# A change to a kernel

A Trainium2 kernel in raw Bass. Each change is traced through the code before it is run; then its result is given, and at the end why.

## The inputs

From the reference program:

~~~python
D_MODEL = 1024
BATCH = 1
SEQ = 256
DEPTH = 2
DEC_BATCH = 8
DEC_SEQ = 1
PAST_LEN = 2048
PAGE_SIZE = 128
MIX_WIDTH = D_MODEL
HG_WIDTH = 3 * D_MODEL // 8
HG_DK = 64
HG_DV = 64
HG_HEADS = HG_WIDTH // HG_DV
RET_WIDTH = 3 * D_MODEL // 8
RET_DV = 64
RET_HEADS = RET_WIDTH // RET_DV
RET_DK = RET_DV // 2
RET_QK = RET_HEADS * RET_DK
S5_WIDTH = MIX_WIDTH - HG_WIDTH - RET_WIDTH
S5_GROUP = 16
S5_GROUPS = S5_WIDTH // S5_GROUP
S5_STATE = 64
D_FF = 4 * D_MODEL
IN_WIDTH = 4 * HG_WIDTH + 2 * RET_QK + 2 * RET_WIDTH + S5_WIDTH
CHUNK = 16
ROPE_BASE = 10000.0
EPS = 1e-5
ALPHA = (2.0 * DEPTH) ** 0.25
BETA = (8.0 * DEPTH) ** -0.25
kernel_name = "hymba_hgrn2_retnet_s5_deepnorm_step"
~~~

The reference program's inputs, by name, type and shape:

~~~text
x_prompt: float32 [1, 256, 1024]
x_sample: float32 [8, 1, 1024]
state_hgrn: float32 [2, 8, 6, 64, 64]
state_ret: float32 [2, 8, 6, 32, 64]
state_s5_re: float32 [2, 8, 16, 64]
state_s5_im: float32 [2, 8, 16, 64]
w_in: float32 [2, 1024, 2944]
hgrn_lb_logits: float32 [2, 384]
hgrn_norm_w: float32 [2, 64]
ret_norm_w: float32 [2, 384]
s5_log_dt: float32 [2, 16]
s5_a_re: float32 [2, 16, 64]
s5_a_im: float32 [2, 16, 64]
s5_b_re: float32 [2, 16, 64, 16]
s5_b_im: float32 [2, 16, 64, 16]
s5_c_re: float32 [2, 16, 16, 64]
s5_c_im: float32 [2, 16, 16, 64]
s5_d: float32 [2, 256]
s5_glu_w: float32 [2, 256, 256]
s5_glu_b: float32 [2, 256]
w_out: float32 [2, 1024, 1024]
ln1_w: float32 [2, 1024]
ln1_b: float32 [2, 1024]
w_up: float32 [2, 1024, 4096]
w_down: float32 [2, 4096, 1024]
ln2_w: float32 [2, 1024]
ln2_b: float32 [2, 1024]
~~~

## The kernel

This version passes the check below. Parts that the changes do not touch are left out, as marked.

~~~python
from contextlib import ExitStack
import numpy as np
import concourse.bass as bass
from concourse import mybir
ALU = mybir.AluOpType
ACT = mybir.ActivationFunctionType
F32 = mybir.dt.float32
F32R = mybir.dt.float32r
U8 = mybir.dt.uint8
DEPTH = 2
D_MODEL = 1024
SEQ = 256
NSAMP = 8
PAST_LEN = 2048
T = SEQ + NSAMP
KT = D_MODEL // 128
HEADS = 6
DV = 64
HG_FT = HEADS * DV // 128
# ... lines 20 to 36 left out
DOWN_B = UP_B + FF_TILES // 2
N_CHUNKS = DOWN_B + 2 * KT
# ... lines 39 to 52 left out
N_TILES = tile_index(N_CHUNKS - 1) + 1
# ... lines 54 to 65 left out
    _at += _n
N_CV = _at
MATS = 512 + 512 + 512 + 512
PLAN = [{c: [] for c in range(N_CHUNKS)} for _ in range(DEPTH)]
def _plan(step, *names, layers=range(DEPTH)):
    for layer in layers:
# ... lines 72 to 77 stand in the diff
FIRST_UNITS = 10
ROT_AT = 4
_plan(10, *[("s5_tab_in", 0, _t) for _t in range(4)], layers=(0,))
_plan(11, *[("s5_tab_near", 0, _h) for _h in range(2)], layers=(0,))
for _l in range(DEPTH):
    _plan(S5_FROM[_l], ("s5_sel",), layers=(_l,))
    _plan(S5_FROM[_l] + 1, ("s5_in", 0), layers=(_l,))
    _plan(S5_FROM[_l] + 2, ("s5_in", 1), layers=(_l,))
# ... lines 86 to 95 stand in the diff
    _plan((18, 10)[_l], ("glu", 0), ("glu", 1), layers=(_l,))
    _plan(15 + _s, ("hg_far", 0), ("hg_far", 1), layers=(_l,))
    _plan(16, ("tr_rk", 0), ("tr_rk", 1), ("ret_score", 0), ("ret_score", 1), layers=(_l,))
    _plan(16 + _s, ("tr_hkd", 0), ("tr_hkd", 1), layers=(_l,))
    _plan(17, ("ret_score", 2), ("ret_score", 3), layers=(_l,))
    _plan(18, ("tr_rv_sample",), ("tr_rk_sample",), ("tr_rv", 0), ("tr_rv", 1), ("ret_score", 4), ("ret_score", 5), layers=(_l,))
    _plan(17 + _s, ("hg_o_sample",), ("hg_o", 0), ("hg_o", 1), ("hg_o", 2), ("hg_state",), layers=(_l,))
    _plan(19 + _s, ("hg_ms",), layers=(_l,))
    if _l:
        _plan(21, ("hg_rs", 0), ("hg_rs", 1), ("hg_rs", 2), layers=(_l,))
_plan(20, ("ret_kv", 0), ("ret_kv", 1), ("ret_o", 0), ("ret_o", 1), ("ret_o", 2), ("ret_state",))
_plan(21, ("ret_o_sample",))
_plan(22, ("ret_mu", 0), ("ret_mu", 1), ("ret_mu", 2))
_plan(22, ("hg_rs", 0), ("hg_rs", 1), ("hg_rs", 2), layers=(0,))
_plan(OUT0, ("ret_var",), ("ret_rs", 0), ("ret_rs", 1), ("ret_rs", 2))
for _k in range(KT - 2):
    _plan(OUT0 + _k + 2, ("ln_mu_part", 0, _k))
    _plan(DOWN_B + 2 * _k + 3, ("ln_mu_part", 1, _k))
_plan(UP_A - 1, ("ln1_mu",), ("ln1_var",))
for _l in range(DEPTH - 1):
# ... lines 116 to 122 stand in the diff
for _at in UNIT_ORDER:
    if _at[1][0] not in BY_ROW_TILE:
        UNITS_DONE[_at] = len(UNITS_DONE) + 1
MIX_BANKS = 4
BLOCK = 32
PACKED_LEVELS = 5
def build(nc, xT, weights, vectors, matrices, constants, level_masks, state_hg, state_rt, state_s5,
          y_out, hg_p_out, rt_p_out, s5_p_out, hg_s_out, rt_s_out, s5_s_out):
    with ExitStack() as ctx:
        def sb(name, shape, dt=F32):
            return ctx.enter_context(nc.sbuf_tensor(name, shape, dt))
        def sem(name):
            return ctx.enter_context(nc.semaphore(name))
# ... lines 136 to 147 left out
        masks = sb("masks", [128, PACKED_LEVELS, BLOCK], U8)
# ... lines 149 to 160 left out
        near_packed = sb("near_packed", [128, 2, 2 * HG_FT, BLOCK])
        V_tok = sb("V_tok", [128, 2, 2, 384])
        head_sd = sb("head_sd", [128, 2, 3, HEADS])
        with ExitStack() as mixers:
            def msb(name, shape, dt=F32):
                return mixers.enter_context(nc.sbuf_tensor(name, shape, dt))
            scratch = msb("scratch", [128, 8448])
            Kg = msb("Kg", [128, HG_FT, T])
            Qg = msb("Qg", [128, HG_FT, T])
# ... lines 170 to 174 left out
            late = msb("late", [128, 5760])
        with ExitStack() as mlp:
            def fsb(name, shape, dt=F32):
                return mlp.enter_context(nc.sbuf_tensor(name, shape, dt))
            h_high = fsb("h_high", [128, FF_HALF, T], F32R)
            h_low = fsb("h_low", [128, FF_HALF, T], F32R)
            relu = fsb("relu", [128, 2, T])
            h_full = fsb("h_full", [128, 2, T])
        def flat(a, b):
            return scratch[:, a:b]
# ... lines 185 to 191 stand in the diff
        P1, P2, P3 = flat(0, 512), flat(512, 1024), flat(1024, 1536)
        U_step = flat(1536, 2048).rearrange("p (q s k) -> p q s k", q=4, s=2)
        s5_end = flat(2048, 3072).rearrange("p (r j k) -> p r j k", r=2, j=S5_TILES)
        s5tmp = flat(0, 256).rearrange("p (i r j t) -> p i r j t", i=2, r=2, j=S5_TILES)
        U_wide = flat(8192, 8256).rearrange("p (h q t) -> p h q t", h=2, q=4)
        kt_hg = flat(0, 768).rearrange("p (a b) -> p a b", a=2)
# ... lines 198 to 201 left out
        kdec = [flat(3840 + 1536 * i, 4608 + 1536 * i).rearrange("p (a b) -> p a b", a=3) for i in range(2)]
# ... lines 203 to 244 left out
        unit_done = sem("unit_done")
        unit_free = [sem(f"unit_free{i}") for i in range(MIX_BANKS)]
        level_done = [sem(f"level_done{h}") for h in range(2)]
        far_done = [sem(f"far_done{h}") for h in range(2)]
        score_done = [sem(f"score_done{h}") for h in range(2)]
        y5_done, y5_free = sem("y5_done"), sem("y5_free")
# ... lines 251 to 285 left out
        first_ready = sem("first_ready")
# ... lines 287 to 292 left out
        s5end_ready = sem("s5end_ready")
        xss_ready = sem("xss_ready")
        q_ready = sem("q_ready")
        dec_ready = sem("dec_ready")
# ... lines 297 to 310 left out
        lnc_ready = sem("lnc_ready")
        lns_ready = sem("lns_ready")
        ln_ready = sem("ln_ready")
        hfull_ready = sem("hfull_ready")
        h_ready = sem("h_ready")
# ... lines 316 to 322 stand in the diff
            return UNIT_AT[l, name]
        def wait_unit(eng, l, name):
            if name[0] == "hg_level":
                r, h = name[1:]
                eng.wait_ge(level_done[h], 7 * l + r + 1)
            elif name[0] == "hg_far":
                eng.wait_ge(far_done[name[1]], l + 1)
            elif name[0] == "ret_score":
                eng.wait_ge(score_done[name[1] % 2], 3 * l + name[1] // 2 + 1)
            else:
                eng.wait_ge(unit_done, UNITS_DONE[l, name])
        def bank(l, name):
            return mix_bank[unit_index(l, name) % MIX_BANKS]
        def unit_freed(l, name):
            return unit_free[unit_index(l, name) % MIX_BANKS]
        def need(eng, s, n):
            if n > 0:
                eng.wait_ge(s, n)
        def wait_low(eng, n):
            eng.wait_ge(low_ready, n + 1)
        def dense_tile(eng, l, c):
            eng.wait_ge(chunk_done, l * N_CHUNKS + c + 1)
            g = l * N_TILES + tile_index(c)
            return stream_bank[g % STREAM_BANKS][:, 0:T], tile_free[g % STREAM_BANKS]
        block = ctx.enter_context(nc.Block())
        @block.sync
        def _(sp):
            sp.dma_start(vecs[:, :, :], vectors).then_inc(vecs_loaded, 16)
            for n in range(DEPTH * N_CHUNKS):
# ... lines 352 to 355 left out
                sp.dma_start(w_raw[:, n % RAW_SLOTS, :], weights[n // N_CHUNKS, n % N_CHUNKS]).then_inc(raw_loaded[n % RAW_SLOTS], 16)
# ... lines 357 to 359 left out
        @block.gpsimd
        def _(pool):
            def load_states(l):
                pool.dma_start(S_hg[:, :, :, :], state_hg[l]).then_inc(states_loaded, 16)
                pool.dma_start(S_rt[:, :, :, :], state_rt[l]).then_inc(states_loaded, 16)
            def own_block(l, i):
                pool.wait_ge(vs_ready, 2 * l + i // 3 + 1)
                if i == 0:
                    pool.wait_ge(y5_done, l + 1)
# ... lines 369 to 379 stand in the diff
            pool.dma_start(consts[:, a:a + n], constants[:, a:a + n]).then_inc(steps_loaded, 16)
            pool.memset(s5_near[:, :, :], 0.0).then_inc(cleared, 1)
            pool.memset(near_packed[:, :, :, :], 0.0).then_inc(cleared, 1)
            pool.memset(near[:, :, :, :, :], 0.0).then_inc(cleared, 1)
            pool.memset(st_p[:, :, :], 0.0).then_inc(cleared, 1)
# ... lines 385 to 391 left out
            for l in range(DEPTH):
# ... lines 393 to 395 left out
                else:
                    pool.wait_ge(chunk_done, l * N_CHUNKS)
                    pool.memset(level_space, 0.0).then_inc(cleared, 1)
                for k in range(N_IN):
                    if k > 2:
                        pool.wait_ge(chunk_done, l * N_CHUNKS + k - 2)
# ... lines 402 to 430 left out
        @block.tensor
        def _(pe):
            def unit(l, name):
                g = unit_index(l, name)
                need(pe, unit_free[g % MIX_BANKS], g // MIX_BANKS)
                return mix_bank[g % MIX_BANKS]
            def s5_tab_in(l, u):
# ... lines 438 to 440 left out
                b = unit(l, u)
# ... lines 442 to 444 left out
                mm.then_inc(unit_done, 1)
            def s5_tab_near(l, u):
                lx, h = u[1:]
                pe.wait_ge(pow_ready, 2 * lx + 1)
                b = unit(l, u)
                for jj in range(4):
                    j = 4 * h + jj
                    for r in range(2):
                        for i in range(S5_STEP):
                            o = b[32 * i:32 * i + 32, 128 * jj + 32 * i:128 * jj + 128]
                            mm = pe.matmul(o, BT_s5[:, r, j, :], tab_out[:, r, j, 0:S5_STEP - i, :].rearrange("p d c -> p (d c)"),
                                           start=(r == 0), stop=(r == 1), tile_position=(0, 32 * i))
                mm.then_inc(unit_done, 1)
            def s5_sel(l, u):
                pe.wait_ge(u_ready, 2 * l + 2)
                b = unit(l, u)
                for q in range(4):
                    for i in range(S5_STEP):
                        mm = pe.matmul(b[32 * i:32 * i + 32, 128 * q:128 * q + 128].rearrange("p (s k) -> p s k", s=2), ident[:, 32 * q:32 * q + 32],
                                       U[:, :, i:SEQ:S5_STEP], start=True, stop=True, tile_position=(0, 32 * i))
                mm.then_inc(unit_done, 1)
            def s5_in(l, u):
# ... lines 467 to 470 left out
                b = unit(l, u)
# ... lines 472 to 475 left out
                mm.then_inc(unit_done, 1)
            def s5_in_sample(l, u):
                pe.wait_ge(mats_loaded, 16 * (l + 1))
                pe.wait_ge(uwide_ready, l + 1)
                b = unit(l, u)
                for r in range(2):
                    for h in range(2):
                        at = 64 * r + 32 * h
# ... lines 484 to 492 stand in the diff
                            pe.matmul(o, s5_near[:, 4 * s + q, 32 * t:32 * t + 32], U_step[:, q, s, :], start=True, stop=False, tile_position=(0, 32 * q))
                        for r in range(2):
                            for q in range(4):
# ... lines 496 to 502 stand in the diff
                for j in range(8):
                    q = 32 * (j % 4)
                    o = b[q:q + 32, 8 * (j // 4):8 * (j // 4) + 8]
                    pe.matmul(o, C_s5[:, j, 0, :], s5xs[:, 0, j, :], start=True, stop=False, tile_position=(0, q))
                    mm = pe.matmul(o, Cs[:, j, :], s5xs[:, 1, j, :], start=False, stop=True, tile_position=(0, q))
                mm.then_inc(unit_done, 1)
            def transposes(l, u, src, rows, cols):
                b = unit(l, u)
                for i in range(src.shape[1]):
                    mm = pe.transpose(b[0:rows, 128 * i:128 * i + 128], src[:, i, cols], ident)
                mm.then_inc(unit_done, 1)
            def token_tile(t):
                return slice(128 * t, 128 * t + 128)
            sample = slice(SEQ, T)
# ... lines 517 to 526 left out
            def tr_hk_sample(l, u):
                pe.wait_ge(gate_ready, 9 * l + 9)
                transposes(l, u, Kg, NSAMP, sample)
            def tr_rk_sample(l, u):
                transposes(l, u, KR, NSAMP, sample)
            def tr_rk(l, u):
                pe.wait_ge(ret_ready, 2 * l + 2)
                transposes(l, u, KR, 128, token_tile(u[1]))
# ... lines 535 to 547 stand in the diff
                kd, qd = kdec[r % 2], qdec[r % 2]
                for f in range(3):
                    for t in range(2):
                        for i in range(4 if r < PACKED_LEVELS else 2 if r == 5 else 1):
                            to = BLOCK * i if r < PACKED_LEVELS else 64 * i
                            left = slice(128 * t + to, 128 * t + to + n)
# ... lines 554 to 568 stand in the diff
                if u[1]:
                    return
                pe.wait_ge(dec_ready, 9 * l + 8)
                banks = [unit(l, ("hg_far", h)) for h in range(2)]
                for f in range(3):
                    for h in range(2):
                        mm = pe.matmul(banks[h][:, 128 * f:128 * f + 128], kdec[1][64 * h:64 * h + 64, f, 0:128],
                                       qdec[1][64 * h:64 * h + 64, f, 128:256], start=True, stop=True, tile_position=(64 * h, 0))
                        if f == 2:
                            mm.then_inc(far_done[h], 1)
            def hg_state(l, u):
                pe.wait_ge(kt_ready, 2 * l + 2)
                b = unit(l, u)
                for ft in range(3):
                    for t in range(2):
                        for h in (2 * ft, 2 * ft + 1):
                            mm = pe.matmul(b[64 * (h % 2):64 * (h % 2) + 64, 64 * ft:64 * ft + 64], kt_hg[:, t, 64 * h:64 * h + 64],
                                           V_tok[:, t, 0, 64 * h:64 * h + 64], start=(t == 0), stop=(t == 1), tile_position=(0, 64 * (h % 2)))
                mm.then_inc(unit_done, 1)
            def hg_kv(l, u):
                ft = u[1]
                pe.wait_ge(ks_ready, 2 * l + 1)
                pe.wait_ge(vown_ready, 6 * l + ft + 1)
# ... lines 592 to 598 stand in the diff
                pe.wait_ge(ks_ready, 2 * l + 2)
                b = unit(l, u)
# ... lines 601 to 615 stand in the diff
                if ft == 0:
                    pe.wait_ge(near_top_ready, 10 * l + 10)
                    pe.wait_ge(far_ready, 2 * l + 2)
                    pe.wait_ge(vtok_ready, 4 * l + 2)
                b = unit(l, u)
                halves = [(h, b[64 * h:64 * h + 64, :], slice(128 * ft + 64 * h, 128 * ft + 64 * h + 64)) for h in range(2)]
                for h, o, hc in halves:
                    pe.matmul(o[:, 0:128], V_tok[:, 0, 0, hc], near[:, h, ft, 0, :], start=True, stop=True, tile_position=(0, 64 * h))
                for h, o, hc in halves:
                    pe.matmul(o[:, 128:256], V_tok[:, 0, 0, hc], far[:, h, ft, :], start=True, stop=False, tile_position=(0, 64 * h))
                for h, o, hc in halves:
                    mm = pe.matmul(o[:, 128:256], V_tok[:, 1, 0, hc], near[:, h, ft, 1, :], start=False, stop=True, tile_position=(0, 64 * h))
                mm.then_inc(unit_done, 1)
            def hg_o_sample(l, u):
                pe.wait_ge(qshg_ready, l + 1)
                b = unit(l, u)
# ... lines 632 to 635 left out
                mm.then_inc(unit_done, 1)
            def ret_o_sample(l, u):
                pe.wait_ge(qsrt_ready, l + 1)
                b = unit(l, u)
# ... lines 640 to 643 left out
                mm.then_inc(unit_done, 1)
            def ret_score(l, u):
# ... lines 646 to 648 left out
                pair = [(h, unit(l, ("ret_score", h))) for h in (u[1], u[1] + 1)]
                for h, b in pair:
                    q, i = 32 * (h % 4), h // 4
                    pe.matmul(b[:, 0:256], KR[q:q + 32, i, 0:128], QR[q:q + 32, i, 0:256], start=True, stop=True, tile_position=(q, 0))
                for h, b in pair:
                    q, i = 32 * (h % 4), h // 4
                    pe.matmul(b[:, 256:384], KR[q:q + 32, i, 128:256], QR[q:q + 32, i, 128:256], start=True, stop=True,
                              tile_position=(q, 0)).then_inc(score_done[h % 2], 1)
            def ret_state(l, u):
                pe.wait_ge(ktr_ready, 2 * l + 2)
                pe.wait_ge(vtok_ready, 4 * l + 4)
                b = unit(l, u)
                for heads in ((0, 1, 2, 3), (4, 5)):
                    for t in range(2):
                        for h in heads:
                            q, i = 32 * (h % 4), h // 4
                            mm = pe.matmul(b[q:q + 32, 64 * i:64 * i + 64], kt_rt[:, t, 32 * h:32 * h + 32], V_tok[:, t, 1, 64 * h:64 * h + 64],
                                           start=(t == 0), stop=(t == 1), tile_position=(0, q))
                mm.then_inc(unit_done, 1)
            def ret_o(l, u):
# ... lines 669 to 671 left out
                b = unit(l, u)
                halves = [(h, 64 * (h % 2), b[64 * (h % 2):64 * (h % 2) + 64, :], slice(64 * h, 64 * h + 64)) for h in (2 * ft, 2 * ft + 1)]
                for h, at, o, hc in halves:
                    pe.matmul(o[:, 0:128], V_tok[:, 0, 1, hc], RS[:, h, 0:128], start=True, stop=True, tile_position=(0, at))
                for h, at, o, hc in halves:
                    pe.matmul(o[:, 128:256], V_tok[:, 0, 1, hc], RS[:, h, 128:256], start=True, stop=False, tile_position=(0, at))
                for h, at, o, hc in halves:
                    mm = pe.matmul(o[:, 128:256], V_tok[:, 1, 1, hc], RS[:, h, 256:384], start=False, stop=True, tile_position=(0, at))
                mm.then_inc(unit_done, 1)
            def glu(l, u):
                pe.wait_ge(gelu_done, l + 1)
                b = unit(l, u)
                for k in range(2):
                    mm = pe.matmul(b[:, 0:T], glu_w[:, k, 128 * u[1]:128 * u[1] + 128], Y[:, k, :], start=(k == 0), stop=(k == 1))
                mm.then_inc(unit_done, 1)
            def head_mean(l, u, src):
                b = unit(l, u)
                pe.matmul(b[:, 0:T], cv("head_mean"), src, start=True, stop=True).then_inc(unit_done, 1)
            def head_power(l, u, w):
                b = unit(l, u)
# ... lines 692 to 694 left out
                mm.then_inc(unit_done, 1)
            def head_spread(l, u, w):
                b = unit(l, u)
                for t, n in enumerate((128, 128, NSAMP)):
                    for h in range(2):
                        one = 2 * u[1] + h
                        mm = pe.matmul(b[64 * h:64 * h + 64, 128 * t:128 * t + n], head_sd[0:n, w, t, one:one + 1].broadcast_to([n, 64]), ident[0:n, 0:n],
                                       start=True, stop=True, tile_position=(0, 64 * h))
                mm.then_inc(unit_done, 1)
# ... lines 704 to 718 left out
            def ln_mu_part(l, u):
                w, k = u[1:]
                b = unit(l, (f"ln{w + 1}_mu",)) if k == 0 else bank(l, (f"ln{w + 1}_mu",))
                pe.wait_ge(res_ready, 16 * l + 8 * w + k + 1)
                pe.matmul(b[:, 0:T], cv("model_mean"), (X1, X)[w][:, k, :], start=(k == 0), stop=False)
            def model_mean(l, u, w, ready, src):
                mean = ready is res_ready
                b = bank(l, u) if mean else unit(l, u)
                for k in range(KT - 2 if mean else 0, KT):
                    pe.wait_ge(ready, 16 * l + 8 * w + k + 1)
                    mm = pe.matmul(b[:, 0:T], cv("model_mean"), src[:, k, :], start=(k == 0), stop=(k == KT - 1))
                mm.then_inc(unit_done, 1)
            def ln1_mu(l, u):
                model_mean(l, u, 0, res_ready, X1)
            def ln1_var(l, u):
                model_mean(l, u, 0, lnsq_ready, sq)
            def ln2_mu(l, u):
                model_mean(l, u, 1, res_ready, X)
            def ln2_var(l, u):
# ... lines 738 to 744 stand in the diff
                n = l * N_CHUNKS + c
                g = l * N_TILES + tile_index(c)
                bnk = stream_bank[g % STREAM_BANKS]
                first = c < DOWN_A or (UP_B <= c < DOWN_B) or (c - DOWN_A) % 2 == 0
                last = c < DOWN_A or (UP_B <= c < DOWN_B) or (c - DOWN_A) % 2 == 1
                if kks[0] == 0:
                    if first:
                        need(pe, tile_free[g % STREAM_BANKS], g // STREAM_BANKS)
                    wait_low(pe, n)
                down = DOWN_A <= c < UP_B or c >= DOWN_B
                for kk in kks:
# ... lines 756 to 765 left out
                    blk = slice(128 * k % CHUNK, 128 * k % CHUNK + 128)
# ... lines 767 to 772 left out
            for l in range(DEPTH):
                for c in range(N_CHUNKS):
                    if c == OUT0:
                        dense(l, OUT0, range(0, 5))
                        dense(l, OUT0 + 1, range(0, 5))
                        for u in PLAN[l][c]:
# ... lines 779 to 786 left out
                    for u in PLAN[l][c]:
                        units[u[0]](l, u)
        @block.scalar
        def _(act):
            def tile(l, c):
                return dense_tile(act, l, c)
            def got(l, name):
                wait_unit(act, l, name)
                return bank(l, name), unit_freed(l, name)
            def copied(s, n, freed):
                act.wait_ge(s, n)
                act.sem_inc(freed, 1)
            def split_high(n):
                if n >= DEPTH * N_CHUNKS:
# ... lines 801 to 813 left out
            def table_copies(l, lx, part):
# ... lines 815 to 819 left out
                else:
                    for h in range(2):
                        b, fu = got(l, ("s5_tab_near", lx, h))
                        bv = b[:, :].rearrange("p (j n) -> p j n", j=4)
                        for i in range(S5_STEP):
                            rows = slice(32 * i, 32 * i + 32)
                            act.activation(s5_near[rows, 4 * h:4 * h + 4, 32 * i:128], bv[rows, :, 32 * i:128], ACT.Copy).then_inc(tab_ready, 1)
                        copied(tab_ready, 12 * lx + 4 * h + 8, fu)
            def near_top(l, r):
                n = 32 if r == 5 else 64
                for h in range(2):
                    b, fu = got(l, ("hg_level", r, h))
# ... lines 832 to 835 left out
            def near_unpack(l):
                act.wait_ge(near_ready, 10 * l + 10)
                for i in range(4):
                    rows = slice(BLOCK * i, BLOCK * i + BLOCK)
                    act.activation(near[rows, :, :, :, BLOCK * i:BLOCK * i + BLOCK],
                                   near_packed[rows, :, :, :].rearrange("p h (f t) c -> p h f t c", t=2), ACT.Copy).then_inc(near_top_ready, 1)
# ... lines 842 to 844 left out
            def mixer_work(l, c):
                if HF < c <= HF + 3:
# ... lines 847 to 855 left out
                    act.activation(Kg[:, i, :], sig_n[:, i, :], ACT.Copy, scale=one_lb).then_inc(gate_ready, 1)
                elif HQ < c <= HQ + 3:
                    i = c - 1 - HQ
                    p, fr = tile(l, HQ + i)
                    act.activation(Qg[:, i, :], p, ACT.Sigmoid).then_inc(qsig_ready, 1)
# ... lines 861 to 876 left out
                elif RV < c <= RV + 3:
                    i = c - 1 - RV
                    p, fr = tile(l, RV + i)
                    act.activation(Vf[:, 3 + i, :], p, ACT.Copy).then_inc(v_ready, 1)
                    copied(v_ready, 6 * l + 3 + i + 1, fr)
# ... lines 882 to 888 stand in the diff
                    f2 = Fg[:, :, :].rearrange("p f (n c) -> p f n c", c=2)
                    g2 = Gg[:, :, :].rearrange("p f (n c) -> p f n c", c=2)
                    d2 = kdec[0].rearrange("p f (n c) -> p f n c", c=2)
                    act.activation(d2[:, :, :, 1], k2[:, :, :, 1], ACT.Copy).then_inc(first_ready, 1)
                    act.activation(g2[:, :, :, 0], f2[:, :, :, 1], ACT.Copy).then_inc(first_ready, 1)
# ... lines 894 to 926 left out
                if c == 16 + s:
                    for h in range(2):
                        b, fu = got(l, ("hg_far", h))
                        act.activation(far[:, h, :, :], b[:, 0:384].rearrange("p (a b) -> p a b", a=3), ACT.Copy).then_inc(far_ready, 1)
                        copied(far_ready, 2 * l + h + 1, fu)
                if c == 17 + s:
                    for t in range(2):
                        b, fu = got(l, ("tr_hkd", t))
                        act.activation(kt_hg[:, t, :], b[:, 0:384], ACT.Copy).then_inc(kt_ready, 1)
                        copied(kt_ready, 2 * l + t + 1, fu)
                if c == 18 + s:
                    b, fu = got(l, ("hg_o_sample",))
# ... lines 939 to 944 left out
                    for ft in range(3):
                        b, fu = got(l, ("hg_o", ft))
# ... lines 947 to 949 left out
                    b, fu = got(l, ("hg_state",))
# ... lines 951 to 955 left out
                if c == 19:
# ... lines 957 to 960 left out
                    act.activation(kr_tok, b[0:NSAMP, 0:256], ACT.Copy).then_inc(ks_ready, 1)
# ... lines 962 to 977 left out
                if c == 22:
                    b, fu = got(l, ("ret_o_sample",))
                    pq = b[:, 0:32].rearrange("p (i b h) -> p i b h", i=2, b=4)
                    for hp in range(2):
                        for bb in range(2):
                            dst = MIX[64 * hp:64 * hp + 64, 3:6, SEQ:T].rearrange("p f (b c) -> p f b c", c=2)[:, :, :, bb]
                            src = pq[64 * bb:64 * bb + 64, :, :, :]
                            act.activation(dst[:, 0:2, :], src[:, 0, :, hp::2].rearrange("p b h -> p h b"), ACT.Copy).then_inc(ort_copied, 1)
                            act.activation(dst[:, 2, :], src[:, 1, :, hp], ACT.Copy).then_inc(ort_copied, 1)
# ... lines 987 to 999 left out
            def mixer_end(l):
                act.wait_ge(chunk_done, l * N_CHUNKS + N_IN)
# ... lines 1002 to 1048 left out
            for l in range(DEPTH):
                for c in range(N_CHUNKS):
                    split_high(l * N_CHUNKS + c + AHEAD)
# ... lines 1052 to 1073 left out
        @block.vector
        def _(dve):
            last = {"sem": None, "n": 0}
            count = {}
            def put(ins, s=None):
                s = dve_step if s is None else s
                count[s.name] = count.get(s.name, 0) + 1
                ins.then_inc(s, 1)
                last["sem"], last["n"] = s, count[s.name]
            def settle():
                dve.wait_ge(last["sem"], last["n"])
# ... lines 1085 to 1087 left out
            def free(s):
                settle()
                dve.sem_inc(s, 1)
            def got(l, name):
                wait_unit(dve, l, name)
                return bank(l, name), unit_freed(l, name)
# ... lines 1094 to 1099 left out
            def split_low(n):
                if n >= DEPTH * N_CHUNKS:
# ... lines 1102 to 1104 left out
            def split_a(l, part, k, src, m):
                dve.wait_ge(ahigh_ready, 24 * l + 8 * part + k + 1)
                put(tt(a_low[:, m, :], src[:, m, :], a_high[:, m, :].bitcast(F32), ALU.subtract), a_ready)
            def s5_tables(l):
# ... lines 1109 to 1114 left out
                t0, t1, th = par[:, 14:16, :], par[:, 16:18, :], row(TH).unsqueeze(1).broadcast_to(pair)
# ... lines 1116 to 1157 left out
                of_turn = far_turn.unsqueeze(1).broadcast_to([128, 2, n])
                settle()
                chain(tt(far_turn.rearrange("p (j k) -> p j k", j=S5_TILES), row(TH).unsqueeze(2).broadcast_to([128, S5_TILES, S5_CHUNKS]),
                         cv("steps").unsqueeze(1).broadcast_to([128, S5_TILES, S5_CHUNKS]), ALU.mult))
# ... lines 1162 to 1176 left out
                put(cp(mag_step[:, :, :], row(T1).unsqueeze(2).broadcast_to([128, S5_TILES, S5_CHUNKS])))
# ... lines 1178 to 1181 left out
                def wide(i, shape):
                    return row(i).unsqueeze(1).unsqueeze(3).broadcast_to(shape)
# ... lines 1184 to 1186 left out
                gr = row(GR).unsqueeze(2).broadcast_to(one)
                gi = row(GI).unsqueeze(2).broadcast_to(one)
# ... lines 1189 to 1197 left out
                for d in range(S5_STEP):
                    src, dst = tab_out[:, :, :, d, :], tab_out[:, :, :, d + 1, :]
                    put(tt(t0, src, wide(ABR, both), ALU.mult))
                    chain(tt(t1, src, wide(ABI, both), ALU.mult))
# ... lines 1202 to 1207 left out
                for i in range(S5_STEP - 1, 0, -1):
                    src, dst = s5_pow_in[l][:, :, :, i, :], s5_pow_in[l][:, :, :, i - 1, :]
                    put(tt(t0, src, wide(ABR, both), ALU.mult))
                    chain(tt(t1, src, wide(ABI, both), ALU.mult))
# ... lines 1212 to 1214 left out
                    if i == 1:
                        dve.sem_inc(table_ready, 1)
# ... lines 1217 to 1220 left out
            def s5_half(l, h):
                b, fu = got(l, ("s5_in", h))
                bb = b[:, :].rearrange("p (r j k) -> p r j k", r=2, j=4)
                js = slice(4 * h, 4 * h + 4)
                shape = [128, 2, 4, S5_CHUNKS]
                c = rot[:, 0, js, :].unsqueeze(1).broadcast_to(shape)
                s = rot[:, 1, js, :].unsqueeze(1).broadcast_to(shape)
# ... lines 1228 to 1234 left out
                for r in range(2):
                    at = slice(256 * r, 256 * r + 256)
                    put(dve.tensor_tensor_scan(P2[:, at], mag_step[:, js, :].rearrange("p j k -> p (j k)"), P1[:, at], 0.0, ALU.mult, ALU.add))
                settle()
                put(tt(p1, p2, c, ALU.mult))
                chain(tt(p3, p2, s, ALU.mult))
                put(tt(s5_end[:, 0, js, :], p1[:, 0, :, :], p3[:, 1, :, :], ALU.subtract))
                put(tt(s5_end[:, 1, js, :], p1[:, 1, :, :], p3[:, 0, :, :], ALU.add), s5end_ready)
# ... lines 1243 to 1249 stand in the diff
                shape = [128, 2, 4, NSAMP]
                put(tt(U_wide[:, :, :, :], U[:, :, SEQ:T].unsqueeze(2).broadcast_to(shape), cv("quad_sum").unsqueeze(1).unsqueeze(3).broadcast_to(shape), ALU.mult), uwide_ready)
            def s5_states(l):
                settle()
                if l:
# ... lines 1255 to 1265 left out
                def wide(i):
                    return row(i).unsqueeze(1).unsqueeze(3).broadcast_to([128, 2, S5_TILES, NSAMP])
# ... lines 1268 to 1277 left out
                dve.sem_inc(fu, 1)
                dve.sem_inc(xss_ready, 1)
            def s5_gelu_argument(l):
                dve.wait_ge(y5_done, l + 1)
# ... lines 1282 to 1285 left out
                free(y5_free)
# ... lines 1287 to 1295 left out
            def level_decay(l, r):
                half = 1 << r
                k_l, k_r = halves(Kg[:, :, 0:256], half)
                q_l, q_r = halves(Qg[:, :, 0:256], half)
                F_l, F_r = halves(Fg[:, :, :], half)
                G_l, G_r = halves(Gg[:, :, :], half)
                if r >= 2:
                    for h in range(2):
                        wait_unit(dve, l, ("hg_level", r - 2, h))
                if r == 0:
                    dve.wait_ge(gate_ready, 9 * l + 9)
                settle()
                if r == 0:
                    put(tt(halves(kdec[0], 1)[0], k_l, F_r, ALU.mult), dec_ready)
                    put(dve.memset(G_r, 1.0))
                    dve.wait_ge(first_ready, 2 * l + 2)
                    chain(tt(F_r, F_r, F_l, ALU.mult))
                    return
                put(tt(halves(qdec[r % 2], half)[1], q_r, F_r, ALU.mult))
                put(tt(halves(kdec[r % 2], half)[0], k_l, G_l, ALU.mult), dec_ready)
                nb = 3 * SEQ // (2 * half)
                F2 = Fg[:, :, :].rearrange("p f (n c) -> p (f n) c", c=2 * half)
                G2 = Gg[:, :, :].rearrange("p f (n c) -> p (f n) c", c=2 * half)
                settle()
                chain(tt(G2[:, :, 0:half], G2[:, :, 0:half], F2[:, :, 2 * half - 1:2 * half].broadcast_to([128, nb, half]), ALU.mult))
                if r < 7:
                    put(tt(F2[:, :, half:2 * half], F2[:, :, half:2 * half], F2[:, :, half - 1:half].broadcast_to([128, nb, half]), ALU.mult))
            def near_level(l, r):
                m = masks[:, r, :].unsqueeze(1).broadcast_to([128, 2 * HG_FT, BLOCK])
                if r == 0:
                    need(dve, near_top_ready, 10 * l)
                for h in range(2):
                    b, fu = got(l, ("hg_level", r, h))
                    put(dve.copy_predicated(near_packed[:, h, :, :], m, b[:, 0:2 * HG_FT * BLOCK].rearrange("p (a c) -> p a c", a=2 * HG_FT)), near_ready)
                free(got(l, ("hg_level", r, 0))[1])
                dve.sem_inc(fu, 1)
            def rotary(l, X_):
# ... lines 1333 to 1335 left out
                put(tt(X_[:, :, :], X_[:, :, :], cv("cos").unsqueeze(1).broadcast_to([128, 2, T]), ALU.mult))
                chain(tt(sw, sw, cv("sin").unsqueeze(1).broadcast_to([128, 2, T]), ALU.mult))
# ... lines 1338 to 1344 left out
            def hgrn_sample_decay(l):
                dve.wait_ge(states_loaded, 32 * (l + 1))
                S = S_hg[:, :, :, :].rearrange("p a b v -> p (a b) v")
                put(tt(S, S, Fs[:, :, :].rearrange("p a b -> p (a b)").unsqueeze(2).broadcast_to([128, 24, DV]), ALU.mult))
            def hgrn_sample_add(l, ft):
                b, fu = got(l, ("hg_kv", ft))
# ... lines 1351 to 1354 left out
            def hgrn_sample_q(l):
                settle()
                for ft in range(3):
                    put(tt(qs_hg[:, ft, :, :], S_hg[:, ft, :, :], Qg[:, ft, SEQ:T].unsqueeze(2).broadcast_to([128, NSAMP, DV]), ALU.mult),
                        qshg_ready if ft == 2 else None)
            def ret_sample_add(l, i):
                b, fu = got(l, ("ret_kv", i))
# ... lines 1362 to 1365 left out
            def ret_sample_q(l):
                settle()
                for i in range(2):
                    put(tt(qs_rt[:, i, :, :], S_rt[:, i, :, :], QR[:, i, SEQ:T].unsqueeze(2).broadcast_to([128, NSAMP, DV]), ALU.mult),
# ... lines 1370 to 1389 left out
            def mixer_work(l, c):
                if c in (S5_FROM[l] + 2, S5_FROM[l] + 3):
                    s5_half(l, c - S5_FROM[l] - 2)
                s = LATER[l]
                if 6 <= c < 9:
                    hgrn_q(l, c - 6)
                if c == (15, 6)[l]:
# ... lines 1397 to 1411 stand in the diff
                if c == (17, 9)[l]:
                    dve.wait_ge(gel_ready, 3 * l + 1)
                    put(tt(Y, Y, gel, ALU.mult), gelu_done)
                if c == 15 + s:
                    for h in range(2):
                        wait_unit(dve, l, ("hg_level", 6, h))
                    settle()
                    put(tt(kdec[0], Kg[:, :, 0:256], Gg, ALU.mult), dec_ready)
# ... lines 1420 to 1531 left out
            for l in range(DEPTH):
                for c in range(N_CHUNKS):
                    split_low(l * N_CHUNKS + c + AHEAD)
# ... lines 1535 to 1570 left out
                    elif c > DOWN_B:
                        if (c - DOWN_B) % 2 == 0:
                            residual(l, 1, (c - DOWN_B) // 2 - 1)
                        if c == N_CHUNKS - 1:
# ... lines 1575 to 1593 left out
def _constants():
    c = np.zeros((128, N_CV), np.float32)
    def put(name, value):
        a, n = CV[name]
        c[:, a:a + n] = value
# ... lines 1599 to 1603 left out
    pos = np.concatenate([np.arange(SEQ), np.full(NSAMP, PAST_LEN)]).astype(np.float32)
    ang = (inv[:, None] * pos[None, :]).astype(np.float32).astype(np.float64)
# ... lines 1606 to 1612 left out
    left = 255 - np.arange(256)
    kd = np.zeros((2, 128, 256))
    kd[:, :, :192] = np.exp(left[:, None] * np.repeat(log_gamma, RET_DK)[None, :]).reshape(2, 128, 192)
    put("k_decay", kd.transpose(1, 0, 2).reshape(128, 512))
# ... lines 1617 to 1624 left out
    masks = np.zeros((128, PACKED_LEVELS, BLOCK), np.uint8)
    s, t = np.arange(128)[:, None] % BLOCK, np.arange(BLOCK)[None, :]
# ... lines 1627 to 1640 left out
    def put(name, value):
        at, n = PV[name]
        vec[:, :, at:at + n] = value
# ... lines 1644 to 1694 left out
~~~

## The check

Each version is built for the chip and then run in the instruction-level simulator with its race detector on. The run must end, and the outputs must be finite and agree with the reference within bounds. A version can fail by a data race, a semaphore race, a deadlock, NaN or inf, wrong values, a read of memory that it has not written, or a refusal by the build. The simulator fills memory that was never written with NaN and refuses most reads of bytes that still belong to an earlier tile. The race detector takes semaphore waits and drains, with what follows from them, as order. Queue order serves between TensorE's matmuls and transposes, except in the row-tile case below; on another engine it does not order a compute instruction's write after an earlier compute instruction's read, whatever the distance. It also counts as data races, when nothing orders them, two engines on one PSUM bank and 32-partition quadrant, reads included; two matmuls from different row tiles of one tiling mode into one bank and quadrant; and two Pool instructions in which different Q7 cores both read or both write the same 16 partitions, the cores being counted from each operand's start partition. A wait on an engine's compute instruction covers its earlier compute instructions. Most reads of SBUF or PSUM bytes last written under another tensor's name are refused, padding included.

## Change 1, to the kernel above

~~~diff
--- before.py
+++ after.py
@@ -72,6 +72,7 @@
         PLAN[layer][step] += names
 S5_FROM = (11, 2)
 LATER = (2, 0)
+FIRST_LEVEL = (9, 8)
 TABLES_AT = UP_B + 11
 PIECES = (2, 3, 3, 2, 2, 2, 2, 2, 2)
 TABLE_STEPS = len(PIECES)
@@ -86,10 +87,13 @@
     _plan((14, 5)[_l], ("s5_in_sample",), layers=(_l,))
 for _l in range(DEPTH):
     _s = LATER[_l]
-    for _r in range(7):
+    _plan(FIRST_LEVEL[_l] - 1, ("hg_first", 0), ("hg_first", 1), layers=(_l,))
+    _plan(FIRST_LEVEL[_l], ("hg_first", 2), layers=(_l,))
+    for _r in range(1, 7):
         _plan(8 + _s + _r, *[("hg_level", _r, _h) for _h in range(2)], layers=(_l,))
     _plan(11, ("tr_hi", 0), ("tr_hi", 1), ("tr_hi_sample",), ("tr_hk_sample",), layers=(_l,))
-    _plan((15, 6)[_l], ("s5_out",), layers=(_l,))
+    _plan((14, 5)[_l], ("s5_out", 0), layers=(_l,))
+    _plan((15, 6)[_l], ("s5_out", 1), layers=(_l,))
     _plan((15, 7)[_l], ("s5_out_sample",), layers=(_l,))
     for _f in range(3):
         _plan(13 + _s + _f, ("hg_kv", _f), layers=(_l,))
@@ -116,7 +120,8 @@
     _plan(TABLES_AT, *[("s5_tab_in", _l + 1, _t) for _t in range(4)], layers=(_l,))
     _plan(TABLES_AT + 1, *[("s5_tab_near", _l + 1, _h) for _h in range(2)], layers=(_l,))
 _plan(N_CHUNKS - 1, ("ln2_mu",), ("ln2_var",))
-UNIT_ORDER = [(_l, u) for _l in range(DEPTH) for c in range(N_CHUNKS) for u in PLAN[_l][c] if u[0] not in ("s5_out", "ln_mu_part")]
+UNITS_OF = {"s5_out": lambda u: [], "ln_mu_part": lambda u: [], "hg_first": lambda u: [("hg_level", 0, h) for h in range(2)] if u[1] == 0 else []}
+UNIT_ORDER = [(_l, u) for _l in range(DEPTH) for c in range(N_CHUNKS) for u in PLAN[_l][c] for u in UNITS_OF.get(u[0], lambda u: [u])(u)]
 UNIT_AT = {u: n for n, u in enumerate(UNIT_ORDER)}
 BY_ROW_TILE = ("hg_level", "hg_far", "ret_score")
 UNITS_DONE = {}
@@ -185,7 +190,8 @@
         tab_in = late[:, 0:2048].rearrange("p (j r n) -> p j r n", j=S5_TILES, r=2)
         tab_out = late[:, 2048:4608].rearrange("p (r j d c) -> p r j d c", r=2, j=S5_TILES, d=S5_STEP + 1)
         gates = late[:, 0:1584].rearrange("p (a b) -> p a b", a=6)
-        v_own = late[0:NSAMP, 1584:3632].rearrange("p (i a b) -> p i a b", i=2, a=NSAMP)
+        v_own = [x.rearrange("p (a b) -> p a b", a=NSAMP) for x in (late[0:NSAMP, 1584:2608], late[0:NSAMP, 2608:3632], scratch[0:NSAMP, 3584:4608])]
+        V_OWN = (0, 1, 0, 1, 0, 2)
         vs_tok = late[0:NSAMP, 4608:5376].rearrange("p (a b) -> p a b", a=2)
         ks_tok = late[0:NSAMP, 5376:5760]
         kr_tok = late[0:NSAMP, 3632:3888]
@@ -316,7 +322,6 @@
         a_ready = sem("a_ready")
         s5fin_ready = sem("s5fin_ready")
         cleared = sem("cleared")
-        vown_read = sem("vown_read")
         outs = {n: sem("stored_" + n) for n in ("y", "hg_p", "rt_p", "s5_p", "hg_s", "rt_s", "s5_s")}
         MIX_ORDER = (0, 1, 2, 6, 7, 3, 4, 5)
         def unit_index(l, name):
@@ -369,11 +374,11 @@
                 if 2 <= i <= 4:
                     wait_unit(pool, l, ("hg_kv", i - 2))
                 elif i == 5:
-                    pool.wait_ge(vown_read, 2 * l + 1)
+                    wait_unit(pool, l, ("tr_hkd", 1))
                 elif l:
                     wait_unit(pool, l - 1, ("ret_kv", 1))
                 src = vs_tok[:, i // 3, 128 * (i % 3):128 * (i % 3) + 128]
-                pool.affine_select(out=v_own[:, i % 2, :, :], in_=src.unsqueeze(1).broadcast_to([NSAMP, NSAMP, 128]),
+                pool.affine_select(out=v_own[V_OWN[i]], in_=src.unsqueeze(1).broadcast_to([NSAMP, NSAMP, 128]),
                                    compare_op=ALU.is_equal, fill=0.0, base=0, pattern=[[-1, NSAMP], [0, 128]],
                                    channel_multiplier=1).then_inc(vown_ready, 1)
             a, n = CV["steps"]
@@ -484,9 +489,10 @@
                         mm = pe.matmul(b[:, at:at + 32], B_s5[:, h, r, :], U_wide[:, h, :, :].rearrange("p q t -> p (q t)"), start=True, stop=True)
                 mm.then_inc(unit_done, 1)
             def s5_out(l, u):
-                need(pe, y5_free, l)
-                pe.wait_ge(s5end_ready, 2 * l + 2)
-                for s in range(2):
+                if u[1] == 0:
+                    need(pe, y5_free, l)
+                pe.wait_ge(s5end_ready, 2 * l + 1 + u[1])
+                for s in (u[1],):
                     for t in range(S5_STEP):
                         for q in range(4):
                             o = y5_bank[32 * q:32 * q + 32, s, 64 * t:64 * t + 64]
@@ -496,7 +502,8 @@
                                 o = y5_bank[32 * q:32 * q + 32, s, 64 * t + 1:64 * t + 64]
                                 mm = pe.matmul(o, tab_out[:, r, 4 * s + q, t + 1, :], s5_end[:, r, 4 * s + q, 0:63], start=False, stop=(r == 1),
                                                tile_position=(0, 32 * q))
-                mm.then_inc(y5_done, 1)
+                if u[1]:
+                    mm.then_inc(y5_done, 1)
             def s5_out_sample(l, u):
                 pe.wait_ge(xss_ready, l + 1)
                 b = unit(l, u)
@@ -535,13 +542,31 @@
             def tr_hkd(l, u):
                 pe.wait_ge(dec_ready, 9 * l + 9)
                 transposes(l, u, kdec[0], 128, token_tile(u[1]))
+            def hg_first(l, u):
+                f = u[1]
+                if f == 0:
+                    for h in range(2):
+                        unit(l, ("hg_level", 0, h))
+                    pe.wait_ge(first_ready, 2 * l + 1)
+                    pe.wait_ge(dec_ready, 9 * l + 1)
+                pe.wait_ge(q_ready, 3 * l + f + 1)
+                banks = [bank(l, ("hg_level", 0, h)) for h in range(2)]
+                for t in range(2):
+                    for i in range(4):
+                        block = slice(128 * t + BLOCK * i, 128 * t + BLOCK * i + BLOCK)
+                        for h in range(2):
+                            rows = slice(64 * h, 64 * h + 64)
+                            pos = (64 * h, BLOCK * i)
+                            o = banks[h][BLOCK * i:BLOCK * i + BLOCK, BLOCK * (2 * f + t):BLOCK * (2 * f + t) + BLOCK].rearrange("p (n c) -> p n c", c=2)
+                            qv = Qg[rows, f, block].rearrange("p (n c) -> p n c", c=2)
+                            pe.matmul(o[:, :, 0], Kg[rows, f, block], qv[:, :, 0], start=True, stop=True, tile_position=pos)
+                            mm = pe.matmul(o[:, :, 1], kdec[0][rows, f, block], qv[:, :, 1], start=True, stop=True, tile_position=pos)
+                            if f == 2 and t == 1 and i == 3:
+                                mm.then_inc(level_done[h], 1)
             def hg_level(l, u):
                 r, part = u[1:]
                 if part:
                     return
-                if r == 0:
-                    pe.wait_ge(first_ready, 2 * l + 1)
-                    pe.wait_ge(q_ready, l + 1)
                 pe.wait_ge(dec_ready, 9 * l + r + 1)
                 banks = [unit(l, ("hg_level", r, h)) for h in range(2)]
                 n = BLOCK if r < 6 else 64
@@ -554,15 +579,8 @@
                             right = left if r < PACKED_LEVELS else slice(128 * t + to + n, 128 * t + to + 2 * n)
                             for h in range(2):
                                 rows = slice(64 * h, 64 * h + 64)
-                                pos = (64 * h, to)
-                                o = banks[h][to:to + n, n * (2 * f + t):n * (2 * f + t) + n]
-                                if r == 0:
-                                    ov = o.rearrange("p (n c) -> p n c", c=2)
-                                    qv = Qg[rows, f, right].rearrange("p (n c) -> p n c", c=2)
-                                    pe.matmul(ov[:, :, 0], Kg[rows, f, left], qv[:, :, 0], start=True, stop=True, tile_position=pos)
-                                    mm = pe.matmul(ov[:, :, 1], kd[rows, f, left], qv[:, :, 1], start=True, stop=True, tile_position=pos)
-                                else:
-                                    mm = pe.matmul(o, kd[rows, f, left], qd[rows, f, right], start=True, stop=True, tile_position=pos)
+                                mm = pe.matmul(banks[h][to:to + n, n * (2 * f + t):n * (2 * f + t) + n], kd[rows, f, left], qd[rows, f, right],
+                                               start=True, stop=True, tile_position=(64 * h, to))
                                 if f == 2 and t == 1 and right.stop == SEQ:
                                     mm.then_inc(level_done[h], 1)
             def hg_far(l, u):
@@ -592,7 +610,7 @@
                 b = unit(l, u)
                 for h in range(2):
                     mm = pe.matmul(b[64 * h:64 * h + 64, :].rearrange("p (b v) -> p b v", b=8), ks_tok[:, 128 * ft + 64 * h:128 * ft + 64 * h + 64],
-                                   v_own[:, ft % 2, :, 64 * h:64 * h + 64], start=True, stop=True, tile_position=(0, 64 * h))
+                                   v_own[V_OWN[ft]][:, :, 64 * h:64 * h + 64], start=True, stop=True, tile_position=(0, 64 * h))
                 mm.then_inc(unit_done, 1)
             def ret_kv(l, u):
                 i = u[1]
@@ -601,15 +619,9 @@
                 for h in range(4 * i, min(4 * i + 4, HEADS)):
                     pe.wait_ge(vown_ready, 6 * l + 3 + h // 2 + 1)
                     o = b[32 * (h % 4):32 * (h % 4) + 32, :].rearrange("p (b v) -> p b v", b=8)
-                    mm = pe.matmul(o, kr_tok[:, 32 * h:32 * h + 32], v_own[:, (3 + h // 2) % 2, :, 64 * (h % 2):64 * (h % 2) + 64],
+                    mm = pe.matmul(o, kr_tok[:, 32 * h:32 * h + 32], v_own[V_OWN[3 + h // 2]][:, :, 64 * (h % 2):64 * (h % 2) + 64],
                                    start=True, stop=True, tile_position=(0, 32 * (h % 4)))
-                    if h == 1:
-                        mm.then_inc(vown_read, 1)
-                    if h == 3:
-                        mm.then_inc(vown_read, 1)
-                        pe.wait_ge(vown_read, 2 * l + 2)
-                        pe.sem_inc(unit_done, 1)
-                    if h == 5:
+                    if h in (3, 5):
                         mm.then_inc(unit_done, 1)
             def hg_o(l, u):
                 ft = u[1]
@@ -738,7 +750,7 @@
                 model_mean(l, u, 1, lnsq_ready, sq)
             units = dict(s5_tab_in=s5_tab_in, s5_tab_near=s5_tab_near, s5_sel=s5_sel, s5_in=s5_in, s5_in_sample=s5_in_sample, s5_out=s5_out, s5_out_sample=s5_out_sample, tr_hi=tr_hi, tr_hi_sample=tr_hi_sample,
                          tr_rv=tr_rv, tr_rv_sample=tr_rv_sample, tr_hk_sample=tr_hk_sample, tr_rk_sample=tr_rk_sample, tr_rk=tr_rk, tr_hkd=tr_hkd,
-                         hg_level=hg_level, hg_far=hg_far, hg_state=hg_state, hg_kv=hg_kv, ret_kv=ret_kv, hg_o=hg_o, hg_o_sample=hg_o_sample,
+                         hg_first=hg_first, hg_level=hg_level, hg_far=hg_far, hg_state=hg_state, hg_kv=hg_kv, ret_kv=ret_kv, hg_o=hg_o, hg_o_sample=hg_o_sample,
                          ret_o_sample=ret_o_sample, ret_score=ret_score, ret_state=ret_state, ret_o=ret_o, glu=glu, hg_ms=hg_ms, ret_mu=ret_mu,
                          ret_var=ret_var, hg_rs=hg_rs, ret_rs=ret_rs, ln_mu_part=ln_mu_part, ln1_mu=ln1_mu, ln1_var=ln1_var, ln2_mu=ln2_mu, ln2_var=ln2_var)
             def dense(l, c, kks):
@@ -882,7 +894,7 @@
                 elif HGT < c <= HGT + 5:
                     gate_sigmoid(l, c - 1 - HGT)
                 s = LATER[l]
-                if c == 7 + s:
+                if c == 6 + s:
                     act.wait_ge(gate_ready, 9 * l + 9)
                     act.wait_ge(cleared, 5 + l)
                     k2 = Kg[:, :, 0:256].rearrange("p f (n c) -> p f n c", c=2)
@@ -1243,7 +1255,7 @@
             def hgrn_q(l, j):
                 dve.wait_ge(qsig_ready, 3 * l + j + 1)
                 p, fr = tile(l, HQ + j)
-                put(tt(Qg[:, j, :], Qg[:, j, :], p, ALU.mult), None if j < 2 else q_ready)
+                put(tt(Qg[:, j, :], Qg[:, j, :], p, ALU.mult), q_ready)
                 free(fr)
             def s5_sample_inputs(l):
                 dve.wait_ge(u_ready, 2 * l + 2)
@@ -1397,15 +1409,18 @@
                     s5_states(l)
                 if c == (16, 8)[l]:
                     s5_gelu_argument(l)
-                if 9 + s <= c < 14 + s:
+                if c == FIRST_LEVEL[l] + 1:
+                    near_level(l, 0)
+                if 10 + s <= c < 14 + s:
                     near_level(l, c - 9 - s)
                 if 14 + s <= c < (17 + s, 16)[l]:
                     hgrn_sample_add(l, c - 14 - s)
                 if c == (12, 4)[l]:
                     s5_sample_inputs(l)
-                if c == 7 + s:
+                if c == 6 + s:
                     dve.wait_ge(cleared, 5 + l)
-                if 7 + s <= c < 15 + s:
+                    level_decay(l, 0)
+                if 8 + s <= c < 15 + s:
                     level_decay(l, c - 7 - s)
                 if c == 12:
                     hgrn_sample_decay(l)
~~~

### Trace

1. Hunks in order.
 - FIRST_LEVEL = (9, 8) is new.
 - PLAN: level 0 becomes `hg_first` 0, 1, 2 (chunks 8, 8, 9 in layer 0; 7, 7, 8 in layer 1). `s5_out` becomes two halves (14 and 15; 5 and 6).
 - UNITS_OF: `hg_first` 0 owns both level-0 units, the rest of `hg_first` and `s5_out` none.
 - `v_own` becomes three tiles, the third in scratch[0:8, 3584:4608]; V_OWN maps block to tile. Semaphore `vown_read` is removed.
 - Pool: block 5 waits for `tr_hkd` 1.
 - PE: `s5_out` by half, new `hg_first`, `hg_level` without its r == 0 branch, `hg_kv` and `ret_kv` indexing, `unit_done` on h 3 and 5.
 - ACT: first-level copies move from c = 7+s to 6+s.
 - DVE: `q_ready` on every j; `near_level(l, 0)` at FIRST_LEVEL+1; `level_decay(l, 0)` at 6+s.

2. Unit numbering. Layer 0: level 0 takes g = 0, 1 at chunk 8; `s5_tab_in` takes 2 to 5 at chunk 10; `s5_tab_near` 6, 7, `s5_sel` 8 and level 1 9, 10 at chunk 11. Run-time calls of `unit` happen in the same order, since `hg_first` 0 calls it for both halves and later parts use `bank`. Does g = 4 deadlock? It needs unit_free[0] >= 1, which DVE gives in `near_level(0, 0)` at c = 10, on level_done 1 from PE chunk 9. No printed DVE wait before that point asks for chunk 10's units. g = 8, 9 and 10 need tab 2, tab 3 and tab_near 0, which printed `table_copies` frees for the near tables; the tab_in branch is left out.

3. Layer 1. With `s5_sel` at a: in0 a+1, in1 a+2, in_sample a+3, level 0 a+4 and a+5, out_sample a+6 (added to chunk 7 after `hg_first`), level 1 a+7 and a+8 at chunk 9. a+4 and a+5 need sel and in0 freed, in0 by `s5_half` at c = 4. a+7 needs in_sample, freed in `s5_states` at c = 6. a+8 needs level 0 freed by `near_level(1, 0)` at c = 9, fed from chunk 8. No cycle.

4. `hg_first` waits. f = 0 waits first_ready 2l+1, the ACT write of odd kdec[0] columns, and dec_ready 9l+1, the DVE write of the even ones. Is Kg ordered? DVE reached dec_ready only after `dve.wait_ge(gate_ready, 9 * l + 9)`, so it follows. Qg tile f is covered by q_ready 3l+f+1: layer 0 needs 1, 2, 3; layer 1 needs 4, 5, 6; `hgrn_q` now increments three times a layer. At layer 1 chunk 8 value 6 comes from DVE c = 8, whose tile precedes chunk 8. Any other wait on `q_ready` would be in left-out lines; none printed remains.

5. Does the split leave level 0 incomplete? Columns 32*(2f+t) cover 0 to 191 over f, on quadrants i = 0 to 3, as the old loops did. Each matmul is start and stop, and by the Trainium skill's PSUM page a start clears status bits rather than data, so f = 0's results survive f = 2. Head h keeps row tile 64h and its own bank, so no two row tiles meet. `level_done` rises once per h at f = 2, t = 1, i = 3, giving 7l+1; levels 1 to 6 follow with 7l+r+1.

6. Earlier decay. DVE now runs r = 0 at c = 8 (layer 0) and 6 (layer 1), then r = 1 to 7 at 8+s to 14+s. ACT at the same c waits gate_ready and cleared; DVE waits first_ready 2l+2 before overwriting F_r, which closes ACT's read of Fg. Can ACT wait on itself at c = 6? HF's value is left out. DVE takes HQ tiles at 6 to 8 and the layer-1 S5 selection needs U at chunk 2, which fits HF tiles handled by c = 5. r = 1 at c = 8 starts with `settle()`, after all Qg products. r = 2 rewrites kdec[0] after `wait_unit` for level 0 on both h: closed.

7. `near_level`: layer 0 runs r = 0 at 10 and r = 1 to 4 at 12 to 15; layer 1 runs r = 0 at 9 and r = 1 to 4 at 10 to 13. All five, once each. The clear of near_packed is behind `cleared`, waited at c = 8 and 6.

8. `s5_out` halves. Half s reads s5_end[:, r, 4s+q], written by `s5_half(l, s)`, which increments s5end_ready on its last write; the wait 2l+1+s matches. While half 0 is read, DVE's `s5_half(l, 1)` writes columns 0 to 1535 and j = 4 to 7 of s5_end; U_step at 1536 to 2047 is disjoint. Is s5_near still ordered after ACT, with the wait one lower? Layer 0: g = 10 and 11 at chunk 11 needed tab_near's banks freed, and `copied` frees only after tab_ready. Layer 1: sel and in0 take those banks after the two ln2 units. Half 1's start clears bits of half 0's columns, whose groups are finished; all use row tile 0. y5_done rises once, on half 1, and the y5_free wait sits before half 0. Closed.

9. `v_own`. Blocks 0 to 5 use tiles 0, 1, 0, 1, 0, 2. Blocks 2, 3, 4 wait hg_kv 0, 1, 2: exactly the readers of tiles 0, 1, 0. Block 0 of layer 1 waits ret_kv 1 of layer 0, after every reader. The removed `vown_read` wait guarded tile 1, which block 5 no longer touches.

10. Tile 2 overlaps kdec[0] at 3840 to 4607. Its last printed reader is `tr_hkd`, and Pool waits for part 1, so earlier level reads are covered as well. Columns 3584 to 3839 belong to lines left out; the kdec pitch suggests qdec[0], last read by level 6, earlier on PE. Later occupants between `tr_hkd` and `ret_kv` 1 are not printed. Layer 1 memset of level space waits chunk_done, behind ret_kv's vown wait. Deadlock? `tr_hkd` (18, 16) precedes `ret_kv` at 20 and needs only blocks 0 to 2 before it.

11. `ret_kv`: part 0 runs h = 0 to 3 and increments at 3; part 1 runs 4, 5 and increments at 5. All are row tile 0, and the skill says matmuls complete in program order, so one increment on the last is sound. One count per part agrees with UNITS_DONE.

12. Weighing: no printed fault on any schedule. The riskiest new access is Pool's write into scratch 3584:4608, closed for kdec[0] by `wait_unit(pool, l, ("tr_hkd", 1))`; the remaining doubt is an unprinted scratch alias there. The forecast is a pass.

Verdict before the run: it passes the check (chance of passing: 83 in 100).

### Result

The version passed the check. It also gave the right result on a Trainium2 chip.

## Why change 1 passed

A near version deadlocked:

~~~text
DeadlockException: Deadlock detected!
simulate(): machine quiescent with 10 timeline(s) still parked — deadlock:
  Core 0: PE waits for PL, PL waits for PE.
  Core 0: PE is stuck at I-1546 (EventSemaphore, just before kernel.py:612): vown_ready (Sem141) is 0 and must be >= 1. PL I-471 (TensorScalarAffineSelect, kernel.py:381) would add 1, but PL is stuck at it; 11 more instructions would add to it.
  Core 0: PL is stuck at I-471 (TensorScalarAffineSelect, kernel.py:381): y5_done (Sem130) is 0 and must be >= 1. PE I-1637 (Matmult, kernel.py:503) would add 1, but comes 88 instructions after I-1546, where PE is stuck; 1 more instruction would add to it.
[cut]
~~~

From that version to this one:

~~~diff
--- before.py
+++ after.py
@@ -93,6 +93,6 @@
         _plan(8 + _s + _r, *[("hg_level", _r, _h) for _h in range(2)], layers=(_l,))
     _plan(11, ("tr_hi", 0), ("tr_hi", 1), ("tr_hi_sample",), ("tr_hk_sample",), layers=(_l,))
-    _plan((15, 6)[_l], ("s5_out", 0), layers=(_l,))
-    _plan((16, 7)[_l], ("s5_out", 1), layers=(_l,))
+    _plan((14, 5)[_l], ("s5_out", 0), layers=(_l,))
+    _plan((15, 6)[_l], ("s5_out", 1), layers=(_l,))
     _plan((15, 7)[_l], ("s5_out_sample",), layers=(_l,))
     for _f in range(3):
@@ -492,5 +492,5 @@
                 if u[1] == 0:
                     need(pe, y5_free, l)
-                    pe.wait_ge(s5end_ready, 2 * l + 2)
+                pe.wait_ge(s5end_ready, 2 * l + 1 + u[1])
                 for s in (u[1],):
                     for t in range(S5_STEP):
~~~

It holds because the second half of `s5_out` is issued before `hg_kv` 0 on the TensorE queue. The cycle it avoids stands in the code. `own_block(l, 0)` waits `y5_done` l+1 before its affine select. That select is the first to raise `vown_ready`, and `hg_kv` 0 waits for that count. `y5_done` rises only on half 1 of `s5_out`, so half 1 must precede `hg_kv` 0.

In layer 0 `hg_kv` 0 is planned at 13 + 2 = 15. Half 1 is at `(15, 6)[_l]`, also 15, and its `_plan` call comes before the `hg_kv` loop, so it stands before `hg_kv` 0 in that chunk's list, behind level 5. In layer 1 it is 6 against 13.

The near version had half 1 at `(16, 7)[_l]`. In layer 0 that is behind chunk 15, and the message shows the loop. PE is stuck at I-1546 with `vown_ready` 0, Pool's I-471 wants `y5_done` >= 1, and I-1637 comes 88 instructions after the stuck wait. Layer 1 would have kept 7 before 13 (not run). The differing `s5end_ready` wait is not in the message.

The deciding rule comes from the code and the message: an engine stuck at a wait never issues the later instruction that would satisfy it.

The trace in hindsight. The forecast was right, but the closest risk was not closed. Step 8 notes that `y5_done` rises once, on half 1. Step 10 tests deadlock through `tr_hkd` and `ret_kv` and says it "needs only blocks 0 to 2 before it". Neither asks whether block 0's `y5_done` wait is met before `hg_kv` 0 at chunk 15, which holds only by plan order within that chunk. Step 12 names the scratch write as riskiest instead.

Steps 3, 4 and 6 rest partly on left-out lines (`s5_states`, HQ, HF), and step 10 guesses at qdec[0]. The pass settles the doubt about scratch 3584:4608 for the check; the chip run gave the right result.

To carry over. When a TensorE unit is split or moved to another chunk, follow each semaphore it raises through the other engines back to TensorE waits, and check that the raising unit stands earlier in the issue order, including the order of plan calls within one chunk.
